# Pool gather loop: ordering of the index staging buffer against the value-row gathers

A Trainium2 kernel in raw Bass, reviewed for correctness before it was run.

## The reference

~~~python
import math
import jax, jax.numpy as jnp
from jax import lax
import numpy as np
D_MODEL = 1024
BATCH = 1
SEQ = 1024
DEPTH = 1
D_MIX = D_MODEL
SB_HEADS = 8
HEAD_DIM = 64
SB_WIDTH = SB_HEADS * HEAD_DIM
CONV_GROUPS = 8
CONV_WIDTH = D_MIX - SB_WIDTH
CONV_K = 3
SB_BLOCK = 128
N_KEYS = 128
N_EXPERTS = N_KEYS * N_KEYS
PEER_HEADS = 8
PEER_DK = 256
D_HALF = PEER_DK // 2
PEER_TOPK = 16
PEER_CHUNK = 128
EPS = 1e-6
kernel_name = "hymba_sb_conv_peer_block"
def rmsnorm(x, g):
    xf = x.astype(jnp.float32)
    y = xf * lax.rsqrt(jnp.mean(xf * xf, axis=-1, keepdims=True) + EPS)
    return (y * g.astype(jnp.float32)).astype(x.dtype)
def stick_breaking_attention(q, k, v):
    S = q.shape[2]
    scale = 1.0 / math.sqrt(q.shape[-1])
    outs = []
    for i in range(S // SB_BLOCK):
        t0 = i * SB_BLOCK
        L = t0 + SB_BLOCK
        qb = q[:, :, t0:L].astype(jnp.float32)
        kb = k[:, :, :L].astype(jnp.float32)
        vb = v[:, :, :L].astype(jnp.float32)
        z = jnp.einsum('bhqd,bhkd->bhqk', qb, kb) * scale
        t_pos = t0 + jnp.arange(SB_BLOCK)[:, None]
        s_pos = jnp.arange(L)[None, :]
        mask = s_pos < t_pos
        log_1m = jnp.where(mask, jax.nn.log_sigmoid(-z), 0.0)
        suffix = lax.cumsum(log_1m, axis=3, reverse=True) - log_1m
        a = jnp.where(mask, jnp.exp(jax.nn.log_sigmoid(z) + suffix), 0.0)
        outs.append(jnp.einsum('bhqk,bhkd->bhqd', a, vb))
    return jnp.concatenate(outs, axis=2).astype(q.dtype)
def short_gated_conv(gb, gc, hc, conv_w, conv_b):
    S = hc.shape[1]
    u = gc * hc
    up = jnp.pad(u, ((0, 0), (CONV_K - 1, 0), (0, 0)))
    y = sum(conv_w[j] * up[:, j:j + S] for j in range(CONV_K)) + conv_b
    return gb * y
def peer(xn, wq, keys, u_tab, v_tab):
    B, S, D = xn.shape
    xt = xn.reshape(-1, PEER_CHUNK, D)
    def chunk(xc):
        q = (xc @ wq).reshape(PEER_CHUNK, PEER_HEADS, PEER_DK).astype(jnp.float32)
        s1 = jnp.einsum('thd,hnd->thn', q[..., :D_HALF], keys[0].astype(jnp.float32))
        s2 = jnp.einsum('thd,hnd->thn', q[..., D_HALF:], keys[1].astype(jnp.float32))
        v1, i1 = lax.top_k(s1, PEER_TOPK)
        v2, i2 = lax.top_k(s2, PEER_TOPK)
        cand = (v1[..., :, None] + v2[..., None, :]).reshape(PEER_CHUNK, PEER_HEADS, PEER_TOPK * PEER_TOPK)
        cand_idx = (i1[..., :, None] * N_KEYS + i2[..., None, :]).reshape(PEER_CHUNK, PEER_HEADS, PEER_TOPK * PEER_TOPK)
        best, pos = lax.top_k(cand, PEER_TOPK)
        idx = jnp.take_along_axis(cand_idx, pos, axis=-1)
        g = jax.nn.softmax(best, axis=-1)
        u = u_tab[idx]
        act = jax.nn.gelu(jnp.einsum('td,thkd->thk', xc, u))
        w = g.astype(xc.dtype) * act
        return jnp.einsum('thk,thkd->td', w, v_tab[idx])
    return lax.map(chunk, xt).reshape(B, S, D)
def setup_inputs(seed: int = 0) -> dict:
    key = jax.random.key(seed)
    ks = jax.random.split(key, 14)
    f32 = jnp.float32
    nrm = lambda k, shape, s: jax.random.normal(k, shape, f32) * s
    gain = lambda k, shape: 1.0 + 0.02 * jax.random.normal(k, shape, f32)
    return {
        "x": jax.random.normal(ks[0], (BATCH, SEQ, D_MODEL), f32),
        "mix_norm_g": gain(ks[1], (DEPTH, D_MODEL)),
        "w_in": nrm(ks[2], (DEPTH, D_MODEL, 3 * SB_WIDTH + 3 * CONV_WIDTH), D_MODEL ** -0.5),
        "conv_w": nrm(ks[3], (DEPTH, CONV_K, CONV_WIDTH), 0.5),
        "conv_b": nrm(ks[4], (DEPTH, CONV_WIDTH), 0.02),
        "attn_out_g": gain(ks[5], (DEPTH, SB_WIDTH)),
        "conv_out_g": gain(ks[6], (DEPTH, CONV_WIDTH)),
        "w_out": nrm(ks[7], (DEPTH, D_MIX, D_MODEL), D_MIX ** -0.5),
        "ffn_norm_g": gain(ks[8], (DEPTH, D_MODEL)),
        "peer_wq": nrm(ks[9], (DEPTH, D_MODEL, PEER_HEADS * PEER_DK), D_MODEL ** -0.5),
        "peer_keys": nrm(ks[10], (DEPTH, 2, PEER_HEADS, N_KEYS, D_HALF), D_HALF ** -0.5),
        "peer_u": nrm(ks[11], (DEPTH, N_EXPERTS, D_MODEL), D_MODEL ** -0.5),
        "peer_v": nrm(ks[12], (DEPTH, N_EXPERTS, D_MODEL), 0.5),
        "final_norm_g": gain(ks[13], (D_MODEL,)),
    }
def reference(x, mix_norm_g, w_in, conv_w, conv_b, attn_out_g, conv_out_g, w_out,
              ffn_norm_g, peer_wq, peer_keys, peer_u, peer_v, final_norm_g):
    B, S, D = x.shape
    for layer in range(DEPTH):
        h = rmsnorm(x, mix_norm_g[layer])
        proj = h @ w_in[layer]
        q, k, v, gb, gc, hc = jnp.split(proj, 6, axis=-1)
        heads = lambda t: t.reshape(B, S, SB_HEADS, HEAD_DIM).transpose(0, 2, 1, 3)
        o_attn = stick_breaking_attention(heads(q), heads(k), heads(v))
        o_attn = o_attn.transpose(0, 2, 1, 3).reshape(B, S, SB_WIDTH)
        o_conv = short_gated_conv(gb, gc, hc, conv_w[layer], conv_b[layer])
        mixed = jnp.concatenate([rmsnorm(o_attn, attn_out_g[layer]),
                                 rmsnorm(o_conv, conv_out_g[layer])], axis=-1)
        x = x + mixed @ w_out[layer]
        xn = rmsnorm(x, ffn_norm_g[layer])
        x = x + peer(xn, peer_wq[layer], peer_keys[layer], peer_u[layer], peer_v[layer])
    return rmsnorm(x, final_norm_g)
_drawn_inputs = setup_inputs
def setup_inputs(seed=0):
    import zlib
    import numpy as np
    out = dict(_drawn_inputs(seed))
    spreads = {}
    factors = {}
    for name, (base, spread) in spreads.items():
        noise = np.random.default_rng([zlib.crc32(name.encode()), seed]).standard_normal(out[name].shape)
        drawn = base * np.exp(spread * noise) if base else spread * noise
        out[name] = __import__('jax').numpy.asarray(drawn.astype(out[name].dtype))
    for name, factor in factors.items():
        out[name] = (out[name] * factor).astype(out[name].dtype)
    return out
~~~

## The kernel before

This version failed with a data race:

~~~text
RaceCondition: Single-core race (core 0)
WRITE(cur_idx) without proper synchronization with prior op READ(cur_idx) that updates s_gatv0 to 16, but this WRITE only waited on s_gatv0 >= 0.
Prior Instruction I-605 :  PL DMACopy out=[dt.float32@v_ring_set:[[8192, 128], [1, 1024]]] in=[dt.float32@in_peer_v_set:[[1024, 16384], [1, 1024]], dt.uint32@cur_idx_set:[[8, 128], [1, 1]], R[Pool_last_index_603]] queue=qPoolDynamic mode=Copy oob_is_err=True cce_op=AluOpType.bypass single_packet=False ant_dge_precooked=False  update:S[s_gatv0]+=16
Current Instruction I-645 :  PL TensorCopy wait:S[s_dot]>=1 out=[dt.uint32@cur_idx_set:[[8, 128], [1, 4]]] in=[dt.uint32@idx_set+8:[[512, 128], [1, 4]]]  update:S[s_idx]++1
~~~

Parts that the change does not touch are left out, as marked.

~~~python
from contextlib import ExitStack
import concourse.bass as bass
from concourse import mybir
F32 = mybir.dt.float32
BF16 = mybir.dt.bfloat16
U32 = mybir.dt.uint32
ALU = mybir.AluOpType
ACT = mybir.ActivationFunctionType
AX_X = mybir.AxisListType.X
P = 128
EPS = 1e-6
GELU_CUBE = 0.044715
GELU_SCALE = 1.5957691216057308
LOWEST = -3.0e38
MASKED = -1.0e30
D = 1024
KD = D // P
S = 1024
CHUNKS = S // P
BATCHES = [[0], [1, 2], [3, 4, 5], [6, 7]]
TMAX = max(len(b) for b in BATCHES) * P
HEADS, DH = 8, 64
W = HEADS * DH
JW = W // P
PH, TOPK, NKEYS = 8, 16, 128
LISTS = 2 * PH
SLOTS = PH * TOPK
GROUP = 4
GROUPS = SLOTS // GROUP
EARLY_PARTS = 1
PARTS = 3
RING = 2 * GROUP
PE_COLS = 512
BANKS = 6
WSLOTS = 8
KEYS_STAY = 2
KEEP = 4
# ... lines 38 to 129 left out
COST = {"gate_h": 0.9, "conv_taps": 1.6, "att_soft": 0.8, "att_carry": 0.6, "gain_mix": 1.2, "add_mix": 1.3,
# ... lines 131 to 134 left out
LONG_STEP = 2.0
BY_TOKENS = ("proj", "query", "key_scores", "top_keys", "gate_h", "conv_taps")
def timeline():
# ... lines 138 to 149 left out
    for step in front_steps(0):
# ... lines 151 to 156 left out
        for eng, name, *args in step:
            if name == "experts":
                if not known:
                    out.append(("front", "sp", "load_chunk", 0))
                known = (args[1] + heads_per_search(0)) * TOPK // GROUP
    steps = {bi: front_steps(bi) for bi in range(1, len(BATCHES))}
    total = {bi: sum(weight(bi, s) for s in st) for bi, st in steps.items()}
# ... lines 164 to 254 left out
def build(nc, x, w_in, w_out, wq, keys, u_tab, v_tab, cols_in, g_ffn, g_fin, out):
# ... lines 256 to 287 left out
    with ExitStack() as ctx:
        def sb(name, shape, dt=F32):
            return ctx.enter_context(nc.sbuf_tensor(name, shape, dt))
        def sem(name):
            return ctx.enter_context(nc.semaphore(name))
# ... lines 293 to 310 left out
        cur_idx = sb("cur_idx", [P, RING], U32)
        diag = sb("diag", [P, 2, GROUP, P])
        ident = sb("ident", [P, P])
        neg_tri = sb("neg_tri", [P, P])
# ... lines 315 to 354 left out
        NPAIR = TOPK * TOPK
# ... lines 356 to 367 left out
        vacc = ctx.enter_context(nc.psum_tensor("vacc", [P, PE_COLS], F32))
        banks = [ctx.enter_context(nc.psum_tensor(f"bank{i}", [P, 512], F32)) for i in range(BANKS)]
        o_ps = ctx.enter_context(nc.psum_tensor("o_ps", [P, 512], F32))
        bank = lambda u: banks[bank_no[u]]
        x2_d = nc.dram_tensor("x2_scratch", (CHUNKS, P, D), F32).ap()
        xn_d = nc.dram_tensor("xn_scratch", (CHUNKS, P, D), F32).ap()
        keys_d = nc.dram_tensor("keys_scratch", (P, LISTS * NKEYS), F32).ap()
# ... lines 375 to 394 left out
        s_schain = sem("s_schain")
        s_carry = sem("s_carry")
        s_sfx = sem("s_sfx")
        s_o = sem("s_o")
        s_sq = sem("s_sq")
        s_gain = sem("s_gain")
        s_r2 = sem("s_r2")
        s_fgain = sem("s_fgain")
        s_xn2 = sem("s_xn2")
        s_spx = sem("s_spx")
        s_tk = sem("s_tk")
        s_gd = sem("s_gd")
        s_ge = sem("s_ge")
        s_exp = sem("s_exp")
        s_chunk = [sem(f"s_chunk{i}") for i in range(2)]
        s_idx = sem("s_idx")
        s_go = sem("s_go")
        s_gatu = [sem(f"s_gatu{i}") for i in range(RING)]
        s_gatv = [sem(f"s_gatv{i}") for i in range(RING)]
        s_dot = sem("s_dot")
        s_gsq = sem("s_gsq")
        s_gxg = sem("s_gxg")
        s_gcu = sem("s_gcu")
        s_gex = sem("s_gex")
        s_gde = sem("s_gde")
        s_gre = sem("s_gre")
        s_gw = sem("s_gw")
        s_vd = sem("s_vd")
        s_diag = sem("s_diag")
        s_vp = sem("s_vp")
        s_fsum = sem("s_fsum")
        s_fsq = sem("s_fsq")
        s_fg = sem("s_fg")
        s_y = sem("s_y")
        s_out = sem("s_out")
        block = ctx.enter_context(nc.Block())
        N_SMALL = 8
        BODIES = GROUPS // 2
        def lc_of(c):
            return BATCHES[batch_of(c)].index(c)
        def span(c):
            return slice(lc_of(c) * P, (lc_of(c) + 1) * P)
        def is_wide(c, i, q):
            return c in wide_from and 2 * i + q >= wide_from[c]
        def gather_line(eng_group, eng_front, me):
            for kind, *rest in line:
                if kind == "front":
                    if rest[0] == me:
                        eng_front(rest[1], rest[2:])
                elif eng_group is None:
                    continue
                elif kind == "group":
                    c, g, part = rest
                    eng_group(c, g // 2, g % 2, part, g == 0, g == GROUPS - 1)
                else:
                    c, first, count = rest
                    if count == 1:
                        for q in range(2):
                            for part in range(PARTS):
                                eng_group(c, first, q, part, first == 0 and q == 0, first == BODIES - 1 and q == 1)
                    else:
                        yield c, first, count
        @block.sync
        def _(sp):
            sp.dma_start(cols[:, :], cols_in).then_inc(s_const, 16)
            for half in range(2):
                sp.dma_start(key_src.rearrange("p (h a) d -> p h a d", a=2)[:, :, half, :],
                             keys[0, half].rearrange("h n d -> n h d")).then_inc(s_keyload, 16)
            state = {"x": 0, "w": 0}
            def last_use(n):
                bi, i = divmod(n, per_batch)
                if i < len(proj_tiles()):
                    return ("proj", bi, i)
                if i < len(proj_tiles()) + KD:
                    return ("out", BATCHES[bi][-1], 1, 1)
                return ("query", bi, i - len(proj_tiles()) - KD)
            def load_w():
                n = state["w"]
                state["w"] += 1
                if n >= WSLOTS:
                    sp.wait_ge(s_full, use_no[last_use(n - WSLOTS)] + 1)
                i = n % per_batch
                if i < len(proj_tiles()):
                    kind, j = proj_tiles()[i]
                    col = {"q": 0, "k": 1, "v": 2, "gb": 3, "gc": 4, "hc": 5}[kind] * W + j * P
                    src = w_in[0, :, col:col + P].rearrange("(k p) n -> p k n", p=P)
                    dst = wpool[:, n % WSLOTS, :].rearrange("p (k n) -> p k n", k=KD)
                elif i < len(proj_tiles()) + KD:
                    k = i - len(proj_tiles())
                    src = w_out[0, k * P:(k + 1) * P, :]
                    dst = wpool[:, n % WSLOTS, :]
                else:
                    t = i - len(proj_tiles()) - KD
                    src = wq[0, :, t * P:(t + 1) * P].rearrange("(k p) n -> p k n", p=P)
                    dst = wpool[:, n % WSLOTS, :].rearrange("p (k n) -> p k n", k=KD)
                sp.dma_start(dst, src).then_inc(s_w[n % WSLOTS], 16)
            def front(name, args):
                if name == "load_x":
                    c, = args
                    first_of_batch = c == BATCHES[batch_of(c)][0]
                    if c > 0:
                        sp.wait_ge(s_hn, c)
                    if first_of_batch and c > 0:
                        sp.wait_ge(s_full, use_no[("key_scores", batch_of(c) - 1, LISTS - 1)] + 1)
                    sp.dma_start(xb[:, 0, :], x[0, c * P:(c + 1) * P, :]).then_inc(s_x, 16)
                elif name == "load_x_again":
                    c, = args
                    if c > BATCHES[batch_of(c)][0]:
                        sp.wait_ge(s_spx, 32 * c)
                    else:
                        sp.wait_ge(s_hn, BATCHES[batch_of(c)][-1] + 1)
                    sp.dma_start(xb[:, 0, :], x[0, c * P:(c + 1) * P, :]).then_inc(s_x, 16)
                elif name == "spill":
                    c, = args
                    sp.wait_ge(s_xn2, c + 1)
                    sp.dma_start(x2_d[c], xb[:, 0, :]).then_inc(s_spx, 16)
                    sp.dma_start(xn_d[c], xb[:, 1, :]).then_inc(s_spx, 16)
                elif name == "load_keys":
                    bi, = args
                    c = BATCHES[bi][-1]
                    sp.wait_ge(s_keyspill, 16)
                    sp.wait_ge(s_spx, 32 * (c + 1))
                    sp.wait_ge(s_full, use_no[("turn_xn", c, 1)] + 1)
                    sp.dma_start(xbflat, keys_d).then_inc(s_keysin, 16)
                elif name == "load_chunk":
                    c, = args
                    if c >= 2:
                        sp.wait_ge(s_y, c - 1)
                        sp.wait_ge(s_out, 16 * (c - 1))
                    if c == 1:
                        sp.wait_ge(s_exp, found(0, PH - 1))
                    sp.wait_ge(s_spx, 32 * (c + 1))
                    sp.dma_start(xn[:, c % 2, :], xn_d[c]).then_inc(s_chunk[c % 2], 16)
                    sp.dma_start(acc[:, c % 2, :], x2_d[c]).then_inc(s_chunk[c % 2], 16)
                elif name == "load_final_gain":
                    c, = args
                    sp.wait_ge(s_fsq, c + 1)
                    sp.dma_start(xn[:, c % 2, :], bcast_rows(g_fin)).then_inc(s_fg, 16)
                elif name == "store_y":
                    c, = args
                    sp.wait_ge(s_y, c + 1)
                    sp.dma_start(out[0, c * P:(c + 1) * P, :], acc[:, c % 2, :]).then_inc(s_out, 16)
            def bcast_rows(g):
                return g.rearrange("o d -> (o d)").partition_broadcast(P)
            used = 0
            spill_keys = False
            for kind, *rest in line:
                if kind != "front":
                    continue
                eng, name, *args = rest
                if eng == "sp":
                    if name == "load_x" and args[0] == 0:
                        front(name, args)
                        while state["w"] < WSLOTS:
                            load_w()
                        sp.dma_start(ffn_gain[:, :], bcast_rows(g_ffn)).then_inc(s_fgain, 16)
                    else:
                        front(name, args)
                    if not spill_keys and name == "spill":
                        sp.wait_ge(s_act_free, 4)
                        sp.dma_start(keys_d, keys_home).then_inc(s_keyspill, 16)
                        spill_keys = True
                if eng == "pe":
                    if name in ("proj", "query"):
                        used += 1
                    if name == "out_proj" and args[1] == 1 and args[0] == BATCHES[batch_of(args[0])][-1]:
                        used += KD
                    while state["w"] < min(n_tiles, used + WSLOTS):
                        load_w()
            sp.wait_ge(s_out, 16 * CHUNKS)
        @block.gpsimd
        def _(pool):
            zeroed = [(ident, 0.0), (neg_tri, -1.0), (keep01, 1.0), (bias_m, 0.0)]
            for t, v in zeroed:
                nc.gpsimd.memset(t[:, :], v).then_inc(s_pool0, 1)
            nc.gpsimd.memset(neg_one[:, :], -1.0).then_inc(s_pool, 1)
            nc.gpsimd.memset(ones[:, :], 1.0).then_inc(s_pool, 1)
            nc.gpsimd.memset(eps[:, :], EPS).then_inc(s_pool, 1)
            nc.gpsimd.iota(iota16[:, :], pattern=[[1, TOPK]], base=0, channel_multiplier=0,
                           allow_small_or_imprecise_dtypes=True).then_inc(s_pool, 1)
            pool.wait_ge(s_pool0, len(zeroed))
            nc.gpsimd.affine_select(out=ident[:, :], in_=ident[:, :], compare_op=ALU.not_equal, fill=1.0, base=0,
                                    pattern=[[-1, P]], channel_multiplier=1).then_inc(s_pool, 1)
            nc.gpsimd.affine_select(out=neg_tri[:, :], in_=neg_tri[:, :], compare_op=ALU.is_ge, fill=0.0, base=0,
                                    pattern=[[-1, P]], channel_multiplier=1).then_inc(s_pool, 1)
            nc.gpsimd.affine_select(out=keep01[:, :], in_=keep01[:, :], compare_op=ALU.is_gt, fill=0.0, base=0,
                                    pattern=[[1, P]], channel_multiplier=-1).then_inc(s_pool, 1)
            nc.gpsimd.affine_select(out=bias_m[:, :], in_=bias_m[:, :], compare_op=ALU.is_gt, fill=MASKED, base=0,
                                    pattern=[[1, P]], channel_multiplier=-1).then_inc(s_pool, 1)
            def group(c, i, q, part, first, last):
                if part:
                    return
                n = i + c * BODIES
                h = (2 * i + q) * GROUP // TOPK if isinstance(i, int) else PH - 1
                pool.wait_ge(s_exp, found(c, h))
                G = n * 2 + q
                used = (G - 2) * GROUP
                very_first = c == 0 and isinstance(i, int) and i == 0
                if not very_first:
                    pool.wait_ge(s_dot, G - 1)
                sl = slice(q * GROUP, (q + 1) * GROUP)
                nc.gpsimd.tensor_copy(cur_idx[:, sl], idx[:, c % KEEP, bass.ds(i * RING + q * GROUP, GROUP)])\
                    .then_inc(s_idx, 1)
                pool.wait_ge(s_idx, G + 1)
                pool.sem_inc(s_go, 1)
                for s in range(q * GROUP, (q + 1) * GROUP):
                    nc.gpsimd.indirect_dma_start(u_ring[:, s, :], None, u_tab,
                                                 bass.IndirectOffsetOnAxis(ap=cur_idx[:, s:s + 1], axis=0))\
                        .then_inc(s_gatu[s], 16)
                for s in range(q * GROUP, (q + 1) * GROUP):
                    if not very_first:
                        pool.wait_ge(s_vd, used + s % GROUP + 1)
                        pool.wait_ge(s_vp, used + s % GROUP + 1)
                        pool.sem_inc(s_go, 1)
                    nc.gpsimd.indirect_dma_start(v_ring[:, s, :], None, v_tab,
                                                 bass.IndirectOffsetOnAxis(ap=cur_idx[:, s:s + 1], axis=0))\
                        .then_inc(s_gatv[s], 16)
            for c, first, count in gather_line(group, None, "pool"):
                with pool.Fori(first, first + count) as i:
                    for q in range(2):
                        for part in range(PARTS):
                            group(c, i, q, part, False, False)
        @block.scalar
        def _(act):
            chain = {"ss": 0, "l": 0}
            def ss(ins):
                chain["ss"] += 1
                ins.then_inc(s_ss, 1)
                act.wait_ge(s_ss, chain["ss"])
            def inv_root(dst, src, n, done):
                ss(nc.scalar.activation(dst, src, ACT.Ln, bias=eps[:, 0:1], scale=1.0 / n))
                nc.scalar.activation(dst, dst, ACT.Exp, scale=-0.5).then_inc(done, 1)
            def group(c, i, q, part, first, last):
                if part == 0:
                    return
                n = i + c * BODIES
                sl = slice(q * GROUP, (q + 1) * GROUP)
                if part == 1:
                    act.wait_ge(s_gcu, n * 2 + q + 1)
                    nc.scalar.activation(g_ex[:, sl], g_cu[:, sl], ACT.Exp, scale=-GELU_SCALE * GELU_CUBE)\
                        .then_inc(s_gex, 1)
                    return
                act.wait_ge(s_gw, n * 2 + q + 1)
                for s in range(GROUP):
                    ins = nc.scalar.activation(diag[:, q, s, :], ident[:, :], ACT.Copy,
                                               scale=g_w[:, q * GROUP + s:q * GROUP + s + 1])
                ins.then_inc(s_diag, 1)
            def front(name, args):
                if name == "norm_x":
                    c, = args
                    bi = batch_of(c)
                    if c == 0:
                        act.wait_ge(s_pool, 8)
                        act.wait_ge(s_const, 16)
                    act.wait_ge(s_x, 16 * x_loads[("load_x", c)])
                    if c - 1 in BATCHES[bi]:
                        act.wait_ge(s_full, use_no[("turn_h", c - 1, 1)] + 1)
                    ss(nc.scalar.activation(xb[:, 1, :], xb[:, 0, :], ACT.Square, accum_out=st[:, 0:1]))
                    ss(nc.scalar.activation(st[:, 1:2], st[:, 0:1], ACT.Ln, bias=eps[:, 0:1], scale=1.0 / D))
                    ss(nc.scalar.activation(st[:, 2:3], st[:, 1:2], ACT.Exp, scale=-0.5))
                    nc.scalar.activation(xb[:, 1, :], xb[:, 0, :], ACT.Copy, scale=st[:, 2:3]).then_inc(s_hn, 1)
                elif name == "store_h":
                    c, = args
                    if c > 0:
                        act.wait_ge(s_exp, found(BATCHES[batch_of(c)][0] - 1, PH - 1))
                    for k in range(KD):
                        u = ("turn_h", c, k // 4)
                        if k % 4 == 0:
                            act.wait_ge(s_full, use_no[u] + 1)
                        ins = nc.scalar.activation(hT[:, k, span(c)], bank(u)[:, (k % 4) * P:(k % 4 + 1) * P],
                                                   ACT.Copy, scale=gm[:, k:k + 1])
                        if k % 4 == 3:
                            ins.then_inc(s_act_free, 1)
                elif name == "store_proj":
                    bi, t = args
                    kind, j = proj_tiles()[t]
                    chunks = BATCHES[bi]
                    T = len(chunks) * P
                    u = ("proj", bi, t)
                    act.wait_ge(s_full, use_no[u] + 1)
                    src = bank(u)[:, 0:T]
                    if kind == "k":
                        ins = nc.scalar.activation(kT[:, j, chunks[0] * P:chunks[0] * P + T], src, ACT.Copy)
                    elif kind == "q":
                        ins = nc.scalar.activation(qT[:, j, 0:T], src, ACT.Copy, scale=DH ** -0.5)
                    elif kind == "v":
                        if bi == KEYS_STAY:
                            act.wait_ge(s_keyspill, 16)
                        ins = nc.scalar.activation(vN[:, chunks[0]:chunks[0] + len(chunks), j * P:(j + 1) * P],
                                                   src.rearrange("p (c n) -> p c n", n=P), ACT.Copy)
                    else:
                        if bi + j > 0:
                            act.wait_ge(s_u, bi * JW + j)
                        ins = nc.scalar.activation(hcs[:, 0:T], src, ACT.Copy)
                    ins.then_inc(s_act_free, 1)
                elif name == "conv_tap2":
                    bi, j = args
                    T = len(BATCHES[bi]) * P
                    act.wait_ge(s_u, bi * JW + j + 1)
                    nc.scalar.activation(ct[:, 0:T], cu[:, 2:2 + T], ACT.Identity, bias=cb[:, j:j + 1],
                                         scale=cw[:, 2, j:j + 1]).then_inc(s_tap2, 1)
                elif name == "att_log":
                    m, = args
                    i = att_no[m]
                    act.wait_ge(s_full, use_no[("att", m)] + 1)
                    if i > 1:
                        act.wait_ge(s_soft, i - 1)
                    lg = lt[:, i % 2, :]
                    z = bank(("att", m))[:, :]
                    chain["l"] += 1
                    nc.scalar.activation(lg, z, ACT.Abs).then_inc(s_lchain, 1)
                    act.wait_ge(s_lchain, chain["l"])
                    chain["l"] += 1
                    nc.scalar.activation(lg, lg, ACT.Exp, scale=-1.0).then_inc(s_lchain, 1)
                    act.wait_ge(s_lchain, chain["l"])
                    nc.scalar.activation(lg, lg, ACT.Ln, bias=ones[:, 0:1]).then_inc(s_log, 1)
                elif name == "att_exp":
                    m, = args
                    i = att_no[m]
                    act.wait_ge(s_sfx, i + 1)
                    if i > 1:
                        act.wait_ge(s_o, i - 1)
                    nc.scalar.activation(ab[:, i % 2, :], bank(("att", m))[:, :], ACT.Exp).then_inc(s_act_free, 1)
                elif name == "square_mix":
                    c, = args
                    act.wait_ge(s_o, att_no[(c, 1, 0)] + 1)
                    act.wait_ge(s_dve_free, freed_by[("proj", batch_of(c), len(proj_tiles()) - 1)][1])
                    if c > BATCHES[batch_of(c)][0]:
                        act.wait_ge(s_full, use_no[("turn_xn", c - 1, 1)] + 1)
                        act.wait_ge(s_spx, 32 * c)
                    nc.scalar.activation(xb[:, 1, 0:W], o_ps[:, :], ACT.Square)
                    nc.scalar.activation(xb[:, 1, W:2 * W].rearrange("p (j t) -> p j t", j=JW), ocT[:, :, span(c)],
                                         ACT.Square).then_inc(s_sq, 1)
                elif name == "root_mix":
                    c, = args
                    u = ("sum", c)
                    act.wait_ge(s_full, use_no[u] + 1)
                    if c > 0:
                        act.wait_ge(s_dve_free, freed_by[("out", c - 1, 1, 1)][1])
                    ss(nc.scalar.activation(st[:, 4:6], bank(u)[:, 0:2], ACT.Ln, bias=eps[:, 0:1], scale=1.0 / W))
                    nc.scalar.activation(st[:, 6:8], st[:, 4:6], ACT.Exp, scale=-0.5).then_inc(s_act_free, 1)
                elif name == "square_x2":
                    c, = args
                    act.wait_ge(s_dve_free, freed_by[("out", c, 1, 1)][1])
                    act.wait_ge(s_full, use_no[("sum", c)] + 1)
                    ss(nc.scalar.activation(xb[:, 1, :], xb[:, 0, :], ACT.Square, accum_out=st[:, 8:9]))
                    ss(nc.scalar.activation(st[:, 9:10], st[:, 8:9], ACT.Ln, bias=eps[:, 0:1], scale=1.0 / D))
                    nc.scalar.activation(st[:, 10:11], st[:, 9:10], ACT.Exp, scale=-0.5).then_inc(s_r2, 1)
                elif name == "store_xn":
                    c, = args
                    for i in range(2):
                        u = ("turn_xn", c, i)
                        act.wait_ge(s_full, use_no[u] + 1)
                        nc.scalar.activation(hT[:, 4 * i:4 * i + 4, span(c)],
                                             bank(u)[:, :].rearrange("p (k t) -> p k t", k=4), ACT.Copy)\
                            .then_inc(s_act_free, 1)
                elif name == "store_query":
                    bi, t = args
                    T = len(BATCHES[bi]) * P
                    u = ("query", bi, t)
                    act.wait_ge(s_full, use_no[u] + 1)
                    if t >= 2:
                        act.wait_ge(s_full, use_no[("key_scores", bi, t - 2)] + 1)
                    nc.scalar.activation(qt_tile(t)[:, 0:T], bank(u)[:, 0:T], ACT.Copy).then_inc(s_act_free, 1)
                elif name == "gate_exp":
                    c, h0 = args
                    n = heads_per_search(batch_of(c)) * TOPK
                    act.wait_ge(s_gd, search_no[(c, h0)])
                    nc.scalar.activation(gexp[:, 0:n], gdif[:, 0:n], ACT.Exp).then_inc(s_ge, 1)
                elif name == "final_root":
                    c, = args
                    act.wait_ge(s_fsum, c + 1)
                    ss(nc.scalar.activation(xn[:, c % 2, :], acc[:, c % 2, :], ACT.Square, accum_out=st[:, 11:12]))
                    ss(nc.scalar.activation(st[:, 12:13], st[:, 11:12], ACT.Ln, bias=eps[:, 0:1], scale=1.0 / D))
                    nc.scalar.activation(st[:, 13:14], st[:, 12:13], ACT.Exp, scale=-0.5).then_inc(s_fsq, 1)
            nc.scalar.preload_act_table_set("natural_log_exp_and_others")
            for i in range(4):
                act.wait_ge(s_full, i + 1)
                nc.scalar.activation(key_dst[:, 4 * i:4 * i + 4, :], bank(("turn_keys", i))[:, :], ACT.Copy)\
                    .then_inc(s_act_free, 1)
            for c, first, count in gather_line(group, front, "act"):
                with act.Fori(first, first + count) as i:
                    for q in range(2):
                        for part in range(PARTS):
                            group(c, i, q, part, False, False)
        @block.tensor
        def _(pe):
            def take(u):
                if before[u]:
                    freed(before[u])
                return bank(u)
            def w_tile(n):
                pe.wait_ge(s_w[n % WSLOTS], 16 * (n // WSLOTS + 1))
                return wpool[:, n % WSLOTS, :]
            def freed(u):
                eng, count = freed_by[u]
                pe.wait_ge(s_act_free if eng == "act" else s_dve_free, count)
            def group(c, i, q, part, first, last):
                if part != 2:
                    return
                n = i + c * BODIES
# ... lines 796 to 801 left out
                pe.wait_ge(s_diag, n * 2 + q + 1)
                for s in range(GROUP):
                    pe.wait_ge(s_gatv[q * GROUP + s], (n + 1) * 16)
                    ins = nc.tensor.matmul(vacc[:, :], diag[:, q, s, :], v_ring[:, q * GROUP + s, 0:PE_COLS],
                                           start=first and s == 0, stop=last and s == GROUP - 1,
                                           skip_group_check=True)
                    if wide:
                        ins = nc.tensor.matmul(o_ps[:, :], diag[:, q, s, :], v_ring[:, q * GROUP + s, PE_COLS:D],
                                               start=first_wide and s == 0, stop=last and s == GROUP - 1,
                                               skip_group_check=True)
                    ins.then_inc(s_vp, 1)
            def front(name, args):
# ... lines 814 to 825 left out
                elif name == "proj":
# ... lines 827 to 829 left out
                    T = len(chunks) * P
# ... lines 831 to 911 left out
                elif name == "query":
                    bi, t = args
                    T = len(BATCHES[bi]) * P
# ... lines 915 to 948 left out
        def _(dve):
# ... lines 950 to 959 left out
            def group(c, i, q, part, first, last):
                n = i + c * BODIES
                G = n * 2 + q
                sl = slice(q * GROUP, (q + 1) * GROUP)
                if part == 2:
                    weights(G, sl)
                    if is_wide(c, i, q):
                        dve.sem_inc(s_vd, GROUP)
                    else:
                        add_rows(c, G, q, first)
                    return
                if first and part == 0:
                    dve.wait_ge(s_chunk[c % 2], 32 * (c // 2 + 1))
                half = q * GROUP + part * GROUP // 2
                for s in range(half, half + GROUP // 2):
                    dve.wait_ge(s_gatu[s], (n + 1) * 16)
                    ins = nc.vector.tensor_tensor_reduce(out=u_ring[:, s, :], in0=u_ring[:, s, :],
# ... lines 977 to 983 left out
                nc.vector.tensor_tensor(g_sq[:, sl], xx, xx, ALU.mult).then_inc(s_gsq, 1)
                nc.vector.tensor_tensor(g_xg[:, sl], xx, gate[:, c % KEEP, bass.ds(i * RING + q * GROUP, GROUP)],
                                        ALU.mult).then_inc(s_gxg, 1)
                dve.wait_ge(s_gsq, G + 1)
# ... lines 988 to 997 left out
            def add_rows(c, G, q, first):
                dve.wait_ge(s_gw, G + 1)
                for k in range(GROUP):
                    if not (first and c == 0 and k == 0):
                        dve.wait_ge(s_vd, G * GROUP + k)
                    s = q * GROUP + k
                    dve.wait_ge(s_gatv[s], (G // 2 + 1) * 16)
                    nc.vector.scalar_tensor_tensor(out=acc[:, c % 2, PE_COLS:D], in0=v_ring[:, s, PE_COLS:D],
                                                   scalar=g_w[:, s:s + 1], in1=acc[:, c % 2, PE_COLS:D],
                                                   op0=ALU.mult, op1=ALU.add).then_inc(s_vd, 1)
            def front(name, args):
                if name == "gate_h":
                    bi, j = args
                    T = len(BATCHES[bi]) * P
# ... lines 1012 to 1027 left out
                elif name == "conv_taps":
                    bi, j = args
                    T = len(BATCHES[bi]) * P
# ... lines 1031 to 1234 left out
_ARGS = ["x", "w_in", "w_out", "peer_wq", "peer_keys", "peer_u", "peer_v", "cols", "ffn_norm_g", "final_norm_g"]
def kernel(**inputs):
# ... lines 1237 to 1246 left out
    for name in _ARGS:
        a = _np.ascontiguousarray(data[name])
        arrays[f"in_{name}"] = a
        args.append(nc.dram_tensor(f"in_{name}", a.shape, mybir.dt.from_np(a.dtype), kind="ExternalInput").ap())
    out = nc.dram_tensor("out", (1, S, D), F32, kind="ExternalOutput").ap()
# ... lines 1252 to 1255 left out
~~~

## The change

Each expert group stages four index columns in `cur_idx`, gathers four rows of `u_tab`, then gathers four rows of `v_tab` once the ring slots are free. The u gathers are issued ahead of the waits for `v_ring`, so the dot products can start early. The change makes Pool wait for the v gathers that last used the same half of `cur_idx` before it copies new indices in. This removes the reported write-after-read on `cur_idx` and keeps the early u gathers.

~~~diff
--- before.py
+++ after.py
@@ -591,8 +591,10 @@
                 used = (G - 2) * GROUP
                 very_first = c == 0 and isinstance(i, int) and i == 0
                 if not very_first:
                     pool.wait_ge(s_dot, G - 1)
+                    for s in range(q * GROUP, (q + 1) * GROUP):
+                        pool.wait_ge(s_gatv[s], n * 16)
                 sl = slice(q * GROUP, (q + 1) * GROUP)
                 nc.gpsimd.tensor_copy(cur_idx[:, sl], idx[:, c % KEEP, bass.ds(i * RING + q * GROUP, GROUP)])\
                     .then_inc(s_idx, 1)
                 pool.wait_ge(s_idx, G + 1)
~~~

## The check

The check is the build for the chip, then a run in the instruction-level simulator with its race detector on. The run must end, and the outputs must be finite and agree with the reference within bounds. The ways it can end:

A. it passes
B. a data race: two accesses to the same memory (SBUF, PSUM or DRAM) that nothing orders, a PSUM bank conflict among them
C. a semaphore race: a wait that different increments can meet, or an increment or clear that is not ordered with a wait and can change what the wait sees
D. deadlock or hang: instructions wait on each other for ever, whether the build finds the cycle, the simulator stops, or the run times out
E. NaN or inf turns up in an output or on the way
F. wrong values: finite, but they differ from the reference by more than the check allows
G. a read of memory that was never written or still holds another tile's data, or an access out of bounds
H. the build refuses the kernel: no space, an operand or instruction that the hardware rules do not allow, or a check of the builder such as low-precision accumulation
I. the chip stops the program with an error

## The review, before the run

**The reported race on `cur_idx`.** Group G = 2n+q rewrites half q, last read by the gathers of group G-2. The v gathers are now covered by `pool.wait_ge(s_gatv[s], n * 16)`. Before body n, exactly n gathers have been issued on each slot semaphore, so the wait needs all of them and nothing else can meet it. For G = 2 it waits for 16, the value named in the report. The u gathers are covered through `s_dot >= G - 1`, because DVE waited for `s_gatu` first. Closed.

**Counts and hangs.** The awaited gathers were issued two groups earlier in Pool's own order, so the wait cannot block itself. `very_first` skips both halves of body 0. The largest wait is 127*16 = 2032. A loop-register value in a wait is already used by PE and DVE as `(n + 1) * 16`. Safe.

**`u_ring`.** The gather of G follows `s_dot >= G - 1`, so the dots of G-2 are finished. Safe.

**`v_ring`.** Each slot waits for `s_vd` and `s_vp` at `(G-2)*GROUP + k + 1`. That is DVE's and PE's use of the same slot in G-2. Safe. The sequencer-side `dve.sem_inc(s_vd, GROUP)` on wide groups follows the weight chain's own waits, so earlier adds should have retired.

**`g_w`.** DVE rewrites half q at G, and ACT read it for `diag` at G-2. The weights need ACT's exponential of G, which comes after that `diag` work in ACT's order. Safe.

**`diag`, the place that deserves the least trust.** It is `[P, 2, GROUP, P]`, indexed by q, so ACT at group G overwrites what PE reads at G-2. ACT's part 2 waits only for `act.wait_ge(s_gw, n * 2 + q + 1)`. ACT has no wait on `s_vp`, so the order must come through DVE and Pool.

The chain back from `s_gw` of G is as follows:
- DVE's weights of G follow its dots of G, which waited for `s_gatu` of G.
- Pool issued those u gathers after the v gathers of G-1.
- The last v gather of G-1 waited for `s_vp >= (G-3)*4 + 4 = (G-2)*4`, which is PE through G-3.
- The wait that covers G-2, `s_vp >= (G-1)*4`, is made by the v gathers of G. They come after the u gathers of G.
- `add_rows` of G-1 waits for `s_gatv` of G-1, which again carries only PE through G-3.

With G = 2, ACT may write `diag[:, 0]` knowing only `s_vp >= 0`, while PE's group 0 matmuls raise it to 4.

The new wait does not help. `s_gatv` at n*16 says the rows of G-2 have landed, not that PE has multiplied them with `diag`. Had the `s_vp` wait stood before the u gathers, it would have ordered this buffer as well as `cur_idx`. The added wait replaces only the `cur_idx` part.

Two things, among others, could close the gap. One is a wait on `s_vp` in the hidden DVE lines. The lines after `s_gsq` are about enough for the cubic term and the four-step weight chain, and no such wait is suggested. The other is ACT or DVE waiting on `s_full` for later PE front work. That can order some early groups, but the `Fori` bodies contain no front steps, so nothing there supplies it.

The earlier run stopped at Pool's copy for G = 2, which precedes ACT's `diag` write for G = 2. That run therefore says nothing about this buffer.

**Numerics, shapes, build.** No operand, dtype or shape changes. The additions are plain waits. If every access is ordered, the values are those of the intended algorithm.

Chances: A 0.17, B 0.74, C 0.03, D 0.02, E 0.005, F 0.015, G 0.005, H 0.01, I 0.005.

Forecast: B

## The result

The version failed with a data race.

~~~text
RaceCondition: Single-core race (core 0)
WRITE(diag) without proper synchronization with prior op READ(diag) which is PE instruction #1087, but this WRITE is only synchronized with PE instructions through #1086.
Prior Instruction I-14373 :  PE Matmult wait:S[s_gatv4]>=192 out=[dt.float32@vacc_set:[[512, 128], [1, 512]]] in=[dt.float32@v_ring_set+4096:[[8192, 128], [1, 512]], dt.float32@diag_set+512:[[1024, 128], [1, 128]]] start_tensor_calc=False stop_tensor_calc=False tile_size=(128, 128) tile_position=(0, 0)  update:S[s_vp]++1
Current Instruction I-10457 : ACT Activation wait:S[s_gw]>=26 out=[dt.float32@diag_set+512:[[1024, 128], [1, 128]]] in=[dt.float32@ident_set:[[128, 128], [1, 128]], 0, dt.float32@g_w_set+4:[[8, 128], [1, 1]], 0] func=ActivationFunctionType.Copy 
~~~

## The repair

A later version passed the same check. Against the failing version:

~~~diff
--- before.py
+++ after.py
@@ -631,18 +631,20 @@
                     return
                 n = i + c * BODIES
                 sl = slice(q * GROUP, (q + 1) * GROUP)
                 if part == 1:
                     act.wait_ge(s_gcu, n * 2 + q + 1)
                     nc.scalar.activation(g_ex[:, sl], g_cu[:, sl], ACT.Exp, scale=-GELU_SCALE * GELU_CUBE)\
                         .then_inc(s_gex, 1)
                     return
                 act.wait_ge(s_gw, n * 2 + q + 1)
+                if not (c == 0 and isinstance(i, int) and i == 0):
+                    act.wait_ge(s_vp, (n * 2 + q - 1) * GROUP)
                 for s in range(GROUP):
                     ins = nc.scalar.activation(diag[:, q, s, :], ident[:, :], ACT.Copy,
                                                scale=g_w[:, q * GROUP + s:q * GROUP + s + 1])
                 ins.then_inc(s_diag, 1)
             def front(name, args):
                 if name == "norm_x":
                     c, = args
                     bi = batch_of(c)
                     if c == 0:
@@ -958,18 +960,20 @@
                 dve.wait_ge(s_tk, n_tk[0])
             def tkc(ins):
                 count(ins)
                 passed()
             def group(c, i, q, part, first, last):
                 n = i + c * BODIES
                 G = n * 2 + q
                 sl = slice(q * GROUP, (q + 1) * GROUP)
                 if part == 2:
+                    if not (c == 0 and isinstance(i, int) and i == 0):
+                        dve.wait_ge(s_diag, G - 1)
                     weights(G, sl)
                     if is_wide(c, i, q):
                         dve.sem_inc(s_vd, GROUP)
                     else:
                         add_rows(c, G, q, first)
                     return
                 if first and part == 0:
                     dve.wait_ge(s_chunk[c % 2], 32 * (c // 2 + 1))
                 half = q * GROUP + part * GROUP // 2
~~~

## Which parts matter

Each of these was run through the same check:

- only the part of the repair at lines 640 to 640 (from `for s in range(GROUP):`) of the failing version: passed the check
- only the part of the repair at lines 967 to 967 (from `weights(G, sl)`) of the failing version: failed with a data race, as before

## Why

The fault is that ACT rewrites `diag` without knowing that PE has finished with the same half. `diag` is `[P, 2, GROUP, P]` and is indexed by `q`, so group G = 2n+q overwrites what PE reads in group G-2. ACT's part 2 waits only on `act.wait_ge(s_gw, n * 2 + q + 1)`, a semaphore that tracks the weights and not the matmuls.

The message can be placed exactly. ACT's wait is `s_gw>=26`, so G = 25, which is n = 12 and q = 1 in chunk 0. Its output `diag_set+512` is q = 1, slot 0. The PE matmul waits on `s_gatv4` for 192 = (n+1)*16, so n = 11. Slot 4 is q = 1, k = 0, so this is the first matmul of group 23, which reads `diag_set+512`.

The order that ACT does inherit comes through DVE and Pool:
- The weights of 25 follow the dots of 25, which wait for the u gathers of 25.
- Pool issues those u gathers after the v gathers of 24.
- The last v gather of 24 waited for `s_vp` at `used + s % GROUP + 1` = 22*4+3+1 = 92, which is groups 0 to 22.

So ACT is ordered after PE only through group 22. That fits "only synchronized with PE instructions through #1086" against a read numbered #1087. The wait that would cover group 23, `s_vp` at 96, belongs to the v gathers of 25. Pool issues those after the u gathers that start this chain.

The lines added in this version do not supply that order. For G = 25 Pool waits for `s_gatv[4]` at 12*16 = 192. That is the same event that lets PE's group 23 matmul start, so it cannot show that the matmul has read `diag`. The lines did cure the `cur_idx` race, which had stopped the earlier run at Pool's copy for G = 2. The missing `diag` order was already missing before the change, because the change only adds waits on Pool, and added waits take no order away.

The curing line is `act.wait_ge(s_vp, (n * 2 + q - 1) * GROUP)` with its guard. PE raises `s_vp` once per slot, on the slot's last matmul, so the value (G-1)*4 means that groups 0 to G-2 are complete. For G = 25 it is 96. Only PE raises `s_vp` in the code printed. The guard skips groups 0 and 1, which have no predecessor in their halves. In the lines printed, PE's group G-2 waits for ACT's earlier `s_diag` and for gathers that Pool issued earlier, so no cycle shows there; a few lines of PE's group are left out, and the run with this wait ended. Run alone, this part passed. It is a real cure, because it orders the write after completion of the read.

The DVE line `dve.wait_ge(s_diag, G - 1)` has nothing to do with this race. It says that ACT has finished building `diag` for G-2, which protects `g_w` from being rewritten too early. It carries nothing about PE's reads of group G-2. Run alone, it failed with a data race as before, and the check passes without it.

The evidence does not settle why the report names group 25 and not group 2, where the Pool chain already lacks the order. PE front work that ACT waits for through `s_full` may order earlier groups, but parts of that schedule are left out. Waiting for `s_vp` before the u gathers would by the same arithmetic order `diag` too, but that is not run.

## On a chip

Harm is possible: if PE lags while ACT rewrites the half, group G-2's rows of `v_ring` are multiplied by the weights of group G and the output is silently wrong. The Trainium skill, "Trainium Architecture — The Big Picture", says that the engines run in parallel with only semaphores between them and that unsynchronised access to one memory is a real hazard; the missing order rests on the code. Nothing shown tells whether the timing on a chip would let it happen.

## The review in hindsight

The review was right in letter, buffer and mechanism. The deciding step was to follow `s_gw` back through DVE and Pool and to find "which is PE through G-3". It also saw that the wait covering G-2 "is made by the v gathers of G. They come after the u gathers of G." The tool's numbers agree: ACT at group 25, PE at group 23, order known through group 22.

It also separated data having landed from data having been used: "`s_gatv` at n*16 says the rows of G-2 have landed, not that PE has multiplied them". That closed off the new wait as a possible cover.

It illustrated the hole with G = 2, while the report names G = 25. It had allowed for this by noting that ACT's waits on `s_full` "can order some early groups", so this is not an error in the argument. Its judgement that `g_w` was already ordered agrees with the run in which the `s_vp` wait alone passed.

## What to carry to other kernels

When a wait is added for one double-buffered tile, list every other buffer with the same reuse distance and find, for each, which semaphore tells the writer that each reader of the old data, on every engine that reads it, is done. A semaphore saying that a reader's input has arrived releases the reader; it does not show that the reader has finished. Count an indirect chain to its end value, because a chain through other engines can fall one group short, as here with `s_vp` at 92 where 96 was needed. A run that stops at an earlier race says nothing about accesses it never reached.
